# A change to a kernel

A Trainium2 kernel in raw Bass. Each change is traced through the code before it is run; then its result is given, and at the end why.

## The inputs

From the reference program:

~~~python
D_MODEL = 1024
BATCH = 1
SEQ = 256
DEPTH = 2
CHUNK = 64
D_FF = 4096
LN_EPS = 1e-5
NORM_EPS = 1e-6
H_A = 4
DK_A = 128
DV_A = 128
CONV_K = 4
A_QK = H_A * DK_A
A_V = H_A * DV_A
H_B = 4
D_B = 128
B_PREV = 8
REL_CLIP = 128
B_W = H_B * D_B
H_C = 8
HKV_C = 2
G_C = H_C // HKV_C
D_C = 64
WINDOW = 128
C_PREV = WINDOW // CHUNK
C_Q = H_C * D_C
C_KV = HKV_C * D_C
N_BRANCH = 3
IN_SPLITS = (A_QK, A_QK, A_V, H_A, H_A, A_V, B_W, B_W, B_W, C_Q, C_KV, C_KV)
D_IN = sum(IN_SPLITS)
N_EVEN = (DEPTH + 1) // 2
N_ODD = DEPTH // 2
EPS = 1e-6
ROPE_THETA = 10000.0
D_FF_2 = -(-(8 * D_MODEL) // (3 * 256)) * 256
CONV_WIDTH = D_MODEL // 2
POOL_WIDTH = D_MODEL - CONV_WIDTH
POOL_WINDOWS = (2, 4, 8, 16)
POOL_GROUP = POOL_WIDTH // len(POOL_WINDOWS)
SHORT_CONV_K = 3
EVEN_IN = 3 * CONV_WIDTH + POOL_WIDTH
HEAD_DIM = 64
NSA_WIDTH = D_MODEL // 2
NSA_HEADS = NSA_WIDTH // HEAD_DIM
NSA_KV_GROUPS = 2
GROUP_SIZE = NSA_HEADS // NSA_KV_GROUPS
KV_WIDTH = NSA_KV_GROUPS * HEAD_DIM
def setup_inputs(seed=0):
    out = dict(first_inputs(seed))
    for name, value in second_inputs(seed + 1).items():
        if name != "x":
            out[name + "_2"] = value
    return out
def setup_inputs(seed=0):
    import zlib
    import numpy as np
    out = dict(_drawn_inputs(seed))
    spreads = {}
    factors = {'b_in': 8.0,
     'a_log': 3.249,
     'gdn_norm_g': 8.0,
     'rel_bias': 8.0,
     'sinks': 8.0,
     'b_gate': 8.0,
     'q_norm_2': 8.0,
     'k_norm_2': 8.0,
     'cmp_pos_2': 6.027,
     'conf_dw_b_2': 7.311,
     'conf_ln_g_2': 4.925,
     'conf_ln_b_2': 8.0}
    for name, (base, spread) in spreads.items():
        noise = np.random.default_rng([zlib.crc32(name.encode()), seed]).standard_normal(out[name].shape)
        drawn = base * np.exp(spread * noise) if base else spread * noise
        out[name] = jnp.asarray(drawn.astype(out[name].dtype))
    for name, factor in factors.items():
        out[name] = (out[name] * factor).astype(out[name].dtype)
    return out
~~~

## The kernel

This version passes the check below. Parts that the changes do not touch are left out, as marked.

~~~python
from contextlib import ExitStack
import numpy as np
import concourse.bass as bass
from concourse import mybir
ALU = mybir.AluOpType
ACT = mybir.ActivationFunctionType
AX = mybir.AxisListType.X
F = mybir.dt.float32
R = mybir.dt.float32r
P = 128
T = 256
D = 1024
# ... lines 13 to 26 left out
C_CNT = C_SIN + 2 * 32
# ... lines 28 to 32 left out
    same = i // 64 == j // 64
# ... lines 34 to 59 left out
    for at, table in ((C_CM1, seen.astype(np.float32)), (C_CMB, np.where(seen, 0.0, NEG)),
                      (C_COS, np.cos(ang)), (C_SIN, np.sin(ang))):
# ... lines 62 to 67 left out
def tsl(t):
    return slice(t * P, t * P + P)
# ... lines 70 to 80 left out
    def up(self, *events, by=1):
        self.count += by
        for event in events:
            self.value[event] = self.count
        return self.handle, by
# ... lines 86 to 113 left out
        self.n, self.emptied, self.full = n, emptied, ("bank", use)
class Operand:
    def __init__(self, hi, lo, ready):
        self.hi, self.lo, self.ready = hi, lo, ready
class Unit:
    def __init__(self, n, src, hi, lo):
        self.n, self.nk, self.src, self.h, self.l = n, src.shape[1], src, hi, lo
        self.used = ("unit", n)
class Tiles:
    def __init__(self, nc, a, ctx):
        self.a = a
        def sb(name, shape, dt=F):
            return ctx.enter_context(nc.sbuf_tensor(name, shape, dt))
# ... lines 127 to 137 left out
        self.PS = ctx.enter_context(nc.psum_tensor("PS", [P, 8, 512], F))
# ... lines 139 to 142 left out
        ctx.enter_context(nc.sbuf_tensor("SCR", [P, room // 4], F))
        self.scratch = nc.dram_tensor("scratch", (4 * 384 + 2 * T * P,), F).ap()
        def at(kb, name, shape, dt=F):
# ... lines 146 to 152 left out
        self.cm = {n: self.CO[:, k * P:(k + 1) * P] for k, n in enumerate(CMAT)}
        self.ident = self.cm["ident"]
# ... lines 155 to 157 left out
        self.SX = at(93.5, "SX", [P, 512])
# ... lines 159 to 213 left out
        self.OTH, self.OTL = at(32, "OTH", [P, 8, T], R), at(40, "OTL", [P, 8, T], R)
# ... lines 215 to 220 left out
        self.VV = at(67.5, "VV", [P, 3, 2, P])
# ... lines 222 to 228 left out
        self.VCB = at(79.5, "VCB", [P, 4, 2, 64])
        self.QTT, self.KTT = at(0, "QTT", [P, 4, T]), at(4, "KTT", [P, 4, T])
# ... lines 231 to 235 left out
        self.PTC = at(81.5, "PTC", [P, 4, P])
# ... lines 237 to 239 left out
        self.GA = self.SX[:, 256:304].rearrange("p (t h k) -> p t h k", t=2, k=3)
# ... lines 241 to 280 left out
        self.small, self.small_loads = {}, []
        c = 0
        for n, (key, src) in enumerate(rows_):
# ... lines 284 to 293 left out
class Program:
    def __init__(self, e, k, s, counted):
        self.e, self.k, self.s, self.counted, self.passed = e, k, s, counted, {}
    def wait_ge(self, name, event):
        sig = self.s[name]
        value = sig.value[event] if self.counted else 0
        if self.passed.get(name, 0) < value:
            self.passed[name] = value
            self.e.wait_ge(sig.handle, value)
    def wait_each(self, events):
        for name, event in events:
            self.wait_ge(name, event)
    def nothing(self, *args):
        pass
    begin = load = cut = vectors = turn = turn_split = scale_x = load_gb = load_rg = store = nothing
# ... lines 309 to 315 stand in the diff
    gd_apply = gd_applied = gd_state = gd_new = gd_out = gd_update = gd_norm = nothing
    even_begin = pooled = mixed = convolved = even_values = channels = even_part = nothing
    odd_begin = load_w1 = odd_kv = odd_win = rotate = keys_out = windows = odd_gate = odd_up = clear_vcb = nothing
    conv_tap = conv_diag = conv_sum = paired = odd_q = cmp_hidden = cmp_turn = cmp_out = features = nothing
    cmp_norm = cmp_keys = cmp_scores = cmp_probs = cmp_probs_turn = odd_scores = odd_scale = odd_turn = odd_out = nothing
    conf_turn = conf_norm = conf_back = nothing
class TensorProgram(Program):
    def emptied(self, b):
        self.wait_each(b.emptied)
# ... lines 325 to 332 left out
    def vectors(self, g, b):
        k, r = self.k, self.k.staged[g][0]
        self.wait_ge(f"d_stage{g}", "landed")
        self.wait_ge("d_ident", "landed")
        self.emptied(b)
        self.e.transpose(k.PS[:, b.n, 0:r], k.STG[g][0:r, :], k.ident[0:r, 0:r]).then_inc(*self.s["mm"].up(b.full))
    def turn(self, b, srcs, ready):
        k = self.k
        self.emptied(b)
        self.wait_ge("d_ident", "landed")
        self.wait_each(ready)
        for n, src in enumerate(srcs):
# ... lines 345 to 398 left out
    def kv_swap(self, l, b):
        k = self.k
        self.wait_ge("proj_v", (l, "kc"))
        self.wait_ge("d_const", "landed")
        self.emptied(b)
# ... lines 404 to 416 stand in the diff
                    self.e.matmul(A.sv[:, n, tsl(kt)], k.YH[:, h, tsl(A.t - kt)], k.cm["flip"],
                                  start=False, stop=kt < A.t, skip_group_check=True)
                ins = self.e.matmul(A.sv[:, n, tsl(A.t)], k.ident, k.cm["pair"], start=False, stop=True,
                                    skip_group_check=True)
        ins.then_inc(*self.s["mm"].up(b.full))
    def att_turn(self, A, b):
        k = self.k
        self.wait_ge("att_v", (A.id, "p"))
        self.emptied(b)
        for i, (n, kt) in enumerate(A.blocks):
            ins = self.e.transpose(k.PS[:, b.n, tsl(i)], A.pv[:, n, tsl(kt)], k.ident)
        ins.then_inc(*self.s["mm"].up(b.full))
    def att_out(self, A, b):
        k = self.k
        self.wait_ge("att_a", (A.id, "pt"))
# ... lines 432 to 439 stand in the diff
        self.wait_ge("gdn_a", (l, "sq", pr))
        self.wait_ge("d_const", "landed")
        self.emptied(b)
        for jj in range(2):
            for t in range(2):
                c_, o_ = 8 * t + 2 * pr + jj, (2 * jj + t) * P
# ... lines 446 to 448 left out
    def turn_roots(self, l, b):
# ... lines 450 to 452 left out
        self.e.transpose(k.PS[0:16, b.n, 0:P], k.NR, k.ident).then_inc(*self.s["mm"].up(b.full))
    def norm(self, l, pr, b):
        k = self.k
        self.wait_ge("gdn_a", (l, "nt"))
        self.emptied(b)
        for jj in range(2):
            for t in range(2):
                c_, o_ = 8 * t + 2 * pr + jj, (2 * jj + t) * P
# ... lines 461 to 463 left out
    def gate_sums(self, l, t, b):
# ... lines 465 to 467 left out
        self.wait_ge("d_const", "landed")
# ... lines 469 to 515 left out
    def level_first(self, l, t, n, b):
        k = self.k
        self.wait_ge("gdn_g", (l, t, "ms", n))
        self.wait_ge("gdn_v", (l, t, "bb", n))
# ... lines 520 to 558 left out
    def gd_out(self, l, t, c, bo, b):
# ... lines 560 to 576 left out
        for h in range(4):
            o_ = k.PS[r, bo.n, tsl(h)]
# ... lines 579 to 582 left out
    def mixed(self, g, b):
        k = self.k
        self.wait_ge("d_pool", "landed")
# ... lines 586 to 589 left out
    def channels(self, t, b):
        k = self.k
        self.wait_ge("even_a", ("rv", t))
# ... lines 593 to 602 left out
        ins = self.e.matmul(k.PS[:, b.n, j * T:j * T + T], k.DG[n % 8], k.ZC[:, j, i:i + T], start=i == 0, stop=i == 30)
        ins.then_inc(*self.s["mm"].up(("dg", n), *([b.full] if j == 1 and i == 30 else [])))
    def paired(self, n, b):
        k = self.k
        self.wait_ge(f"d_pair{2 * n}", "landed")
        self.wait_ge(f"d_pair{2 * n + 1}", "landed")
# ... lines 609 to 621 left out
    def cmp_turn(self, b):
# ... lines 623 to 626 left out
        for n in range(2):
            for m in range(2):
                c0 = 64 * (2 * n + m)
# ... lines 630 to 643 left out
    def cmp_out(self, b):
        k = self.k
        self.wait_ge("odd_a", ("gh", 1, 1))
        self.wait_ge("d_w2", "landed")
        self.emptied(b)
        for n in range(2):
            for g in range(2):
                for m in range(2):
                    c0 = (2 * n + g) * 64
# ... lines 653 to 662 left out
    def cmp_scores(self, n, t, par, b):
# ... lines 664 to 668 left out
        for i in range(4):
            ins = self.e.matmul(k.PS[:, b.n, 32 * i:32 * i + 32], k.QTT[r, i, tsl(t)], k.KCT[r, i // 2, :],
                                start=True, stop=True)
        ins.then_inc(*self.s["mm"].up(b.full))
    def cmp_probs_turn(self, n, b):
        k = self.k
        self.wait_ge("odd_v", ("pcm", n))
# ... lines 676 to 693 stand in the diff
        self.emptied(b)
        for m, (x, n, kt) in enumerate(blocks):
            ins = self.e.transpose(k.PS[:, b.n, tsl(m)], I.pv[:, x, n, tsl(kt)], k.ident)
        ins.then_inc(*self.s["mm"].up(b.full))
    def odd_out(self, I, b):
        k = self.k
        t = I.t
# ... lines 701 to 717 stand in the diff
        for j in range(2):
            self.wait_ge("odd_a", ("za", j))
            self.wait_ge("odd_v", ("za", j + 2))
# ... lines 721 to 731 left out
class ScalarProgram(Program):
    def cut(self, u, by_pool):
# ... lines 734 to 738 left out
        self.e.activation(u.hi_out, raw, ACT.Copy).then_inc(*self.s["hi"].up(u.n))
    def turn_split(self, b, hi, lo, event):
        n = hi.shape[1]
        self.wait_ge("mm", b.full)
        self.e.activation(hi, self.k.PS[:, b.n, 0:n * P].rearrange("p (k n) -> p k n", k=n),
                          ACT.Copy).then_inc(*self.s["turn_hi"].up(event))
# ... lines 745 to 766 left out
    def softmax_start(self, A):
        k = self.k
        if A.sink is not None:
            self.wait_ge("att_v", (A.id, "es"))
            self.e.activation(A.es, A.es, ACT.Exp).then_inc(*self.s["att_a"].up((A.id, "es")))
        self.wait_ge("att_v", (A.id, "neg"))
        for h in range(len(A.hs)):
            ins = self.e.activation(A.pv[:, h, :], A.soft[:, h, :], ACT.Exp, bias=A.neg[:, h:h + 1], scale=A.scale,
                                    accum_out=A.sum[:, h:h + 1])
        ins.then_inc(*self.s["att_a"].up((A.id, "exp")))
    def att_turned(self, A, b):
# ... lines 778 to 787 stand in the diff
        self.e.activation(k.s2["BE"], k.BA[:, :, 0:4], ACT.Exp, scale=-1.0).then_inc(*self.s["gdn_a"].up((l, "be")))
        self.wait_ge(k.small_slot["a_log", l], "landed")
        self.e.activation(k.EA, k.small["a_log", l], ACT.Exp).then_inc(*self.s["gdn_a"].up((l, "ea")))
# ... lines 791 to 810 left out
        src = k.QX[:, 2 * pr:2 * pr + 2, :].rearrange("p a b -> p (a b)")
# ... lines 812 to 820 left out
    def turned_roots(self, l, b):
        k = self.k
        self.wait_ge("mm", b.full)
        self.e.activation(k.NT, k.PS[0:16, b.n, 0:P], ACT.Copy).then_inc(*self.s["gdn_a"].up((l, "nt")))
# ... lines 825 to 840 left out
    def gd_flipped(self, l, t, b1, b2):
        k = self.k
        self.wait_ge("mm", b1.full)
        self.e.activation(k.WF["LT"], k.PS[:, b1.n, :], ACT.Copy).then_inc(*self.s["gdn_a"].up((l, t, "lt")))
        self.wait_ge("mm", b2.full)
        self.e.activation(k.WF["AT"], k.PS[:, b2.n, :], ACT.Copy).then_inc(*self.s["gdn_a"].up((l, t, "at")))
    def level_mid(self, l, t, n, b):
        k = self.k
        self.wait_ge("mm", b.full)
        self.e.activation(k.WF["PW"], k.PS[:, b.n, :], ACT.Copy).then_inc(*self.s["gdn_a"].up((l, t, "pw", n)))
    def gd_applied(self, l, t, b1, b2):
        k = self.k
        self.wait_ge("mm", b1.full)
        self.e.activation(k.WF["UU"], k.PS[:, b1.n, :], ACT.Copy).then_inc(*self.s["gdn_a"].up((l, t, "uu")))
        self.wait_ge("mm", b2.full)
        self.e.activation(k.WF["WT"], k.PS[:, b2.n, :], ACT.Copy).then_inc(*self.s["gdn_a"].up((l, t, "wt")))
# ... lines 857 to 878 left out
    def even_values(self, t, b):
        k = self.k
        self.wait_ge("mm", b.full)
        self.e.activation(k.RV[:, t, :], k.PS[:, b.n, :], ACT.Copy).then_inc(*self.s["even_a"].up(("rv", t)))
    def channels(self, t, b):
# ... lines 884 to 886 left out
        self.e.activation(k.VP[:, :, 16 + t * P:16 + t * P + P], k.PS[:, b.n, :].rearrange("p (k n) -> p k n", k=4),
                          ACT.Copy).then_inc(*self.s["even_a"].up(("vp", t)))
    def even_part(self, part, j, b):
        k = self.k
        if part == 1:
            self.wait_ge("mm", b.full)
            self.e.activation(k.CG[:, j, :], k.PS[:, b.n, 0:T], ACT.Copy).then_inc(*self.s["even_a"].up(("cg", j)))
        if part == 0:
            self.wait_ge("even_v", ("y", j))
            self.e.activation(k.YTH[:, j, :], k.YC[:, j, :], ACT.Copy).then_inc(*self.s["even_a"].up(("yh", j)))
    def odd_kv(self, t, b):
        k = self.k
        pv = k.PS[:, b.n, :].rearrange("p (x g d) -> p x g d", x=4, d=64)
# ... lines 900 to 903 left out
        self.e.activation(k.VV[:, 0, t, :], k.PS[:, b.n, 384:512], ACT.Copy).then_inc(*self.s["odd_a"].up(("kv", t)))
# ... lines 905 to 942 left out
    def cmp_turn(self, b):
        k = self.k
        self.wait_ge("mm", b.full)
        for n in range(2):
            for m in range(2):
                c0 = 64 * (2 * n + m)
# ... lines 949 to 971 left out
    def cmp_keys(self, b):
        k = self.k
        self.wait_ge("mm", b.full)
        self.e.activation(k.KCT, k.PS[:, b.n, 0:256].rearrange("p (g n) -> p g n", g=2)[:, :, 0:32],
                          ACT.Copy).then_inc(*self.s["odd_a"].up("kct"))
# ... lines 977 to 983 left out
    def cmp_probs_turn(self, n, b):
        k = self.k
        self.wait_ge("mm", b.full)
        self.e.activation(k.PTC[:, n, :], k.PS[:, b.n, 0:P], ACT.Copy).then_inc(*self.s["odd_a"].up(("ptc", n)))
    def odd_turn(self, I, i, blocks, b):
        k = self.k
        c0 = i * 512
        self.wait_ge("mm", b.full)
        self.e.activation(I.pt[:, c0:c0 + 512], k.PS[:, b.n, :], ACT.Copy).then_inc(*self.s["odd_a"].up((I.id, "pt", i)))
# ... lines 993 to 999 left out
    def conf_back(self, t, b):
# ... lines 1001 to 1007 left out
        self.e.activation(k.OTH[:, 4:8, tsl(t)], k.ZS[:, :, tsl(t)], ACT.Copy).then_inc(*self.s["turn_hi"].up(("conf", t)))
class VectorProgram(Program):
# ... lines 1010 to 1013 left out
    def cut(self, u, by_pool):
# ... lines 1015 to 1017 left out
        self.wait_ge("hi", u.n)
        self.e.tensor_tensor(u.lo_out, raw, u.hi_out.bitcast(F), ALU.subtract).then_inc(*self.s["lo"].up(u.n))
    def vectors(self, g, b):
        k = self.k
        r, c0 = k.staged[g]
        self.wait_ge("mm", b.full)
        self.e.tensor_copy(k.VEC[:, c0:c0 + r], k.PS[:, b.n, 0:r]).then_inc(*self.s["vec"].up(g))
    def turn_split(self, b, hi, lo, event):
        n = hi.shape[1]
        self.wait_ge("turn_hi", event)
        self.e.tensor_tensor(lo, self.k.PS[:, b.n, 0:n * P].rearrange("p (k n) -> p k n", k=n), hi.bitcast(F),
                             ALU.subtract).then_inc(*self.s["turn_lo"].up(event))
    def residual(self, seq, half, t, b, scale, x_ready):
        k = self.k
        xs = k.X[:, t, half * 512:half * 512 + 512]
# ... lines 1033 to 1082 left out
    def key_query(self, l, part, j, b):
# ... lines 1084 to 1086 left out
        self.e.tensor_scalar(k.QK[:, 4 * part + j, :], k.PS[:, b.n, 0:T], k.vec[("qb", "kb")[part], l][:, j:j + 1],
                             128.0 ** -0.5 if part == 0 else 1.0, ALU.add,
                             ALU.mult).then_inc(*self.s["proj_v"].up((l, "qk", 4 * part + j)))
# ... lines 1090 to 1108 left out
    def z_inputs(self, l, t, bz, bo):
        k = self.k
        self.wait_ge("mm", bz.full)
        self.wait_ge("d_bias0", (l, "za"))
        self.e.tensor_tensor(k.Z[:, t, :], k.PS[:, bz.n, :], k.GB[:, 0, 8:520],
# ... lines 1114 to 1128 stand in the diff
        self.e.tensor_reduce(A.max, A.soft, AX, ALU.max).then_inc(*self.s["att_v"].up((A.id, "max")))
        if A.sink is not None:
            self.wait_ge("att_v", (A.id, "max"))
            self.wait_ge(self.k.small_slot["sinks", A.l], "landed")
            self.e.scalar_tensor_tensor(out=A.max, in0=A.max, scalar=A.scale, in1=A.sink, op0=ALU.mult,
                                        op1=ALU.max).then_inc(*self.s["att_v"].up((A.id, "max2")))
            self.wait_ge("att_v", (A.id, "max2"))
            self.e.tensor_scalar(A.neg, A.max, -1.0, None, ALU.mult).then_inc(*self.s["att_v"].up((A.id, "neg")))
            self.e.tensor_tensor(A.es, A.sink, A.max, ALU.subtract).then_inc(*self.s["att_v"].up((A.id, "es")))
        else:
            self.wait_ge("att_v", (A.id, "max"))
            self.e.tensor_scalar(A.neg, A.max, -A.scale, None,
                                 ALU.mult).then_inc(*self.s["att_v"].up((A.id, "neg")))
    def softmax_end(self, A):
        self.wait_ge("att_a", (A.id, "exp"))
        if A.sink is not None:
            self.e.tensor_tensor(A.sum, A.sum, A.es, ALU.add).then_inc(*self.s["att_v"].up((A.id, "sum")))
            self.wait_ge("att_v", (A.id, "sum"))
        self.e.reciprocal(A.rc, A.sum).then_inc(*self.s["att_v"].up((A.id, "rc")))
# ... lines 1148 to 1157 stand in the diff
        up = self.s["gdn_v"].up
        self.wait_ge("gdn_a", (l, "be"))
        self.e.tensor_scalar(sc["BE"], sc["BE"], 1.0, None, ALU.add).then_inc(*up((l, "be1")))
# ... lines 1161 to 1163 left out
        self.wait_ge(k.small_slot["dt_bias", l], "landed")
# ... lines 1165 to 1212 left out
        src = k.QX[:, 2 * pr:2 * pr + 2, :].rearrange("p a b -> p (a b)")
# ... lines 1214 to 1262 left out
    def gd_base(self, l, t):
# ... lines 1264 to 1268 left out
        self.e.scalar_tensor_tensor(out=k.W["BB"], in0=k.W["BB"], scalar=-1.0, in1=heads(k.ident, 4), op0=ALU.mult,
                                    op1=ALU.add).then_inc(*self.s["gdn_v"].up((l, t, "bb", 0)))
        self.wait_ge("gdn_a", (l, t, "lt"))
        self.e.tensor_tensor(k.W["BT"], k.W["LT"], heads(k.cm["t1"], 4),
                             ALU.mult).then_inc(*self.s["gdn_v"].up((l, t, "t0")))
        self.wait_ge("gdn_v", (l, t, "t0"))
        self.e.scalar_tensor_tensor(out=k.W["BT"], in0=k.W["BT"], scalar=-1.0, in1=heads(k.ident, 4), op0=ALU.mult,
                                    op1=ALU.add).then_inc(*self.s["gdn_v"].up((l, t, "bt", 0)))
    def level_add(self, l, t, n, b1, b2):
        k = self.k
        if b1 is not None:
            self.wait_ge("mm", b1.full)
            self.e.scalar_tensor_tensor(out=k.WF["BB"], in0=k.PS[:, b1.n, :], scalar=-1.0, in1=k.WF["BB"], op0=ALU.mult,
                                        op1=ALU.add).then_inc(*self.s["gdn_v"].up((l, t, "bb", n + 1)))
# ... lines 1283 to 1334 left out
        hs = slice(half * 512, half * 512 + 512)
# ... lines 1336 to 1341 left out
        hs = slice(half * 512, half * 512 + 512)
# ... lines 1343 to 1349 left out
    def pooled(self, g):
# ... lines 1351 to 1363 left out
        c0 = C_CNT + 16 * g
# ... lines 1365 to 1393 left out
        src = k.PS[:, b.n, 0:T]
# ... lines 1395 to 1406 left out
    def rotate(self, kind, t, h0, h1, normed, free):
        k = self.k
        up = self.s["odd_v"].up
# ... lines 1410 to 1425 left out
        self.wait_ge("d_const", "landed")
# ... lines 1427 to 1458 left out
        src = bass.AP(base_.tensor, base_.offset, [list(base_.ap[0]), [1, 16], [P, 2], [8, 15]])
# ... lines 1460 to 1462 left out
        self.e.tensor_tensor(k.FB[n][:, :, :, 0:15], src, po, ALU.add).then_inc(*self.s["odd_v"].up(("fb", n)))
    def cmp_norm(self, b):
        k = self.k
        up = self.s["odd_v"].up
# ... lines 1467 to 1475 left out
        self.wait_ge(k.small_slot["k_norm"], "landed")
        self.e.tensor_tensor(kn, kn, heads(k.small["k_norm"][:, 128:192], 2), ALU.mult).then_inc(*up("kn1"))
        self.wait_ge("odd_v", "kn1")
        self.e.tensor_copy(k.KCN[:, :, 1, :], kn).then_inc(*up("kcn"))
    def cmp_scores(self, n, t, par, b):
# ... lines 1481 to 1483 left out
        self.wait_ge("d_const", "landed")
# ... lines 1485 to 1488 left out
        self.e.tensor_reduce(m_, v, AX, ALU.max).then_inc(*self.s["odd_v"].up(("cmax", n)))
        self.wait_ge("odd_v", ("cmax", n))
        self.e.tensor_scalar(m_, m_, -0.125, None, ALU.mult).then_inc(*self.s["odd_v"].up(("cneg", n)))
    def cmp_probs(self, n, t, par):
        k = self.k
        up = self.s["odd_v"].up
        v, su = k.PCMS[n % 2], k.SX[:, 148 + 8 * (n % 2):152 + 8 * (n % 2)]
        self.wait_ge("odd_a", ("cexp", n))
        self.e.tensor_tensor(v, v, heads(k.CO[:, C_CM1 + 32 * t:C_CM1 + 32 * t + 32], 4), ALU.mult).then_inc(*up(("cm", n)))
        self.wait_ge("odd_v", ("cm", n))
# ... lines 1499 to 1505 left out
        self.e.tensor_tensor(su, su, k.GA[:, t, par:8:2, 0], ALU.mult).then_inc(*up(("cgate", n)))
        self.wait_ge("odd_v", ("cgate", n))
        self.e.tensor_tensor(v, v, over(su, 32), ALU.mult).then_inc(*up(("pcm", n)))
    def odd_scale(self, I, i):
        k = self.k
        A = I.views[i]
# ... lines 1512 to 1518 stand in the diff
    def conf_norm(self, t):
        pass
    def conf_turn(self, t, b):
        k = self.k
        o = 44 + 8 * t
        up = self.s["odd_v"].up
# ... lines 1525 to 1533 left out
    def conf_back(self, t, b):
        k = self.k
        self.wait_ge("turn_hi", ("conf", t))
        self.e.tensor_tensor(k.OTL[:, 4:8, tsl(t)], k.ZS[:, :, tsl(t)], k.OTH[:, 4:8, tsl(t)].bitcast(F),
                             ALU.subtract).then_inc(*self.s["turn_lo"].up(("conf", t)))
class GpsimdProgram(Program):
    def begin(self):
        k = self.k
        self.e.dma_start(k.CO[:, P:], k.a["consts"][:, P:]).then_inc(*self.s["d_const"].up("landed", by=16))
        for n, key, dst, src in k.small_loads:
            self.e.dma_start(dst, src).then_inc(*self.s[f"d_small{n}"].up("landed", by=16))
        for g, dst, src in k.stage_loads:
            self.e.dma_start(dst, src).then_inc(*self.s[f"d_stage{g}"].up("landed", by=16))
    def cut(self, u, by_pool):
# ... lines 1548 to 1550 left out
        self.wait_ge("hi", u.n)
        self.e.tensor_tensor(u.lo_out, raw, u.hi_out.bitcast(F), ALU.subtract).then_inc(*self.s["lo_p"].up(u.n))
# ... lines 1553 to 1564 left out
    def rel_begin(self, l, free):
# ... lines 1566 to 1569 left out
        self.e.tensor_copy(k.RBX[:, 256:384], bcast(k.RBX[:, 255:256], 4, 128)).then_inc(*self.s["rel_g"].up((l, "rows")))
        self.wait_ge("rel_g", (l, "rows"))
# ... lines 1572 to 1584 left out
    def z_gate(self, l, t):
# ... lines 1586 to 1588 left out
        self.wait_ge(k.small_slot["norm_g", l], "landed")
        self.e.tensor_tensor(zv, zv, heads(k.small["norm_g", l], 4), ALU.mult).then_inc(*self.s["gdn_g"].up((l, "z", t)))
# ... lines 1591 to 1620 left out
    def even_begin(self):
        k = self.k
        self.e.dma_start(k.PWT, k.a["pool_w_2"][0].rearrange("g c d -> c g d")).then_inc(*self.s["d_pool"].up("landed", by=16))
# ... lines 1624 to 1633 left out
    def odd_begin(self):
# ... lines 1635 to 1639 left out
        self.wait_ge(k.small_slot["q_norm"], "landed")
        self.wait_ge(k.small_slot["k_norm"], "landed")
# ... lines 1642 to 1644 left out
    def rotate(self, kind, t, h0, h1, normed, free):
# ... lines 1646 to 1648 left out
        self.wait_ge("d_const", "landed")
# ... lines 1650 to 1658 left out
        for n, src in ((0, k.RO[t][:, 12:14, :].rearrange("p g d -> p (g d)")), (1, k.VV[:, 2, t, :])):
# ... lines 1660 to 1662 left out
    def windows(self):
        k = self.k
        for n in range(4):
            self.wait_ge(f"d_tok{n}", "landed")
# ... lines 1667 to 1677 left out
    def clear_vcb(self):
        self.wait_ge("odd_v", ("zc", 3))
        self.e.memset(self.k.VCB, 0.0).then_inc(*self.s["odd_g"].up("vcb0"))
# ... lines 1681 to 1688 left out
class SyncProgram(Program):
    def begin(self):
        k = self.k
        for t in range(2):
            self.e.dma_start(k.X[:, t, :], k.a["x"][0, tsl(t), :]).then_inc(*self.s[f"d_x{t}"].up("landed", by=16))
        self.e.dma_start(k.ident, k.a["consts"][:, 0:P]).then_inc(*self.s["d_ident"].up("landed", by=16))
# ... lines 1695 to 1704 left out
class Attention:
    def __init__(self, id, t, hs, nk, pv, at, scale):
        self.id, self.t, self.hs, self.nk, self.pv, self.scale = id, t, hs, nk, pv, scale
        self.sink = None
        self.max, self.neg, self.sum, self.rc, self.es = (at[:, 4 * n:4 * n + len(hs)] for n in range(5))
# ... lines 1710 to 1722 stand in the diff
    for _ in gen:
        pass
class Walk:
# ... lines 1726 to 1768 left out
    def bank(self):
        n, emptied = self.banks.pop(0)
        self.uses += 1
        return Bank(n, self.uses, emptied)
    def drop(self, b, *events):
        self.banks.append((b.n, list(events)))
# ... lines 1775 to 1778 left out
    def turn_hl(self, src, nkt, t, hi, lo, kt0, ready):
        events = []
        for g0 in range(0, nkt, 4):
# ... lines 1782 to 1784 left out
            event = ("turn", self.turns)
# ... lines 1786 to 1829 left out
    def rows(self, w, nk, c0, parts, x, order=None, first_n=2, last_n=2):
        wide = max(off + width for off, width, _ in parts)
        k0s = order or list(range(0, nk, KU))
        nu, g = len(k0s), 0
        if nu <= max(first_n, last_n):
            sizes = [nu]
        else:
            mid = nu - first_n - last_n
            sizes = [first_n] + [2] * (mid // 2) + [1] * (mid % 2) + [last_n]
        for size in sizes:
            held = [(k0, self.take(wsrc(w, k0, min(KU, nk - k0), c0, wide))) for k0 in k0s[g:g + size]]
            for t in range(2):
                for m, (k0, u) in enumerate(held):
                    if m == len(held) - 1 - t * (len(held) - 1):
                        self.late()
                    self.e.rows_part(u, k0, t, parts, x, g == 0 and m == 0, g + m == nu - 1)
                    if t == 1:
                        self.free(u)
                    yield
            g += size
# ... lines 1850 to 1856 left out
    def out_rows(self, w, nk, x, scale, ln, order=None):
# ... lines 1858 to 1916 left out
    def pipeline(self, gens, fill, each):
        live = []
        gens = list(gens)
        while gens or live:
            new = [gens.pop(0)] if gens else []
            keep = []
            for n, g in enumerate(new + live):
                if n == len(new + live) - 1:
                    fill(each)
                try:
                    next(g)
                    keep.append(g)
                except StopIteration:
                    pass
            live = [g for g in keep if g not in new] + new
# ... lines 1932 to 1946 stand in the diff
        if A.kind == "b":
            self.drop(b, ("att_a", (A.id, "exp")))
        e.att_scale(A)
        yield
        b = self.bank()
        e.att_turn(A, b)
        e.att_turned(A, b)
        self.drop(b, ("att_a", (A.id, "pt")))
# ... lines 1955 to 1961 stand in the diff
    def attention_b(self, l, n, t, hs):
        k = self.k
        A = Attention(("b", l, n), t, hs, (t + 1) * P, None, k.SX[:, 24 * n:24 * n + 24], 1.0)
        A.kind, A.l = "b", l
        A.pv = k.PP[n % 2][:, 0:len(hs) * A.nk].rearrange("p (h n) -> p h n", h=len(hs))
        A.pt = k.PT[n % 2]
        A.q = lambda h: k.QK[:, h, tsl(t)]
        A.keys = lambda h: k.QK[:, 4 + h, 0:A.nk]
# ... lines 1970 to 1976 stand in the diff
        nh = len(hs)
        A = Attention(("c", l, n), t, hs, (t + 1) * P, None, k.SX[:, 24 * (n % 5):24 * (n % 5) + 24], 0.125)
        A.kind, A.l = "c", l
        A.pv = k.PP[n % 2][:, 0:nh * A.nk].rearrange("p (h n) -> p h n", h=nh)
        A.pt = k.PT[n % 2]
        A.q = lambda h: k.QC[64 * (h % 2):64 * (h % 2) + 64, h // 2, tsl(t)]
# ... lines 1983 to 1991 stand in the diff
        w_in = a["w_in"][l]
        e.rel_begin(l, self.gb)
        bks = [self.bank(), self.bank()]
        run(self.rows(w_in, 8, 3080, [(0, 512, bks)], self.x, first_n=4))
# ... lines 1996 to 1998 left out
        for part, c0 in enumerate((2056, 2568)):
# ... lines 2000 to 2004 left out
        bks = [self.bank() for _ in range(4)]
# ... lines 2006 to 2075 left out
                if todo:
                    todo.pop(0)()
        done = {"b": [], "c": []}
# ... lines 2079 to 2086 stand in the diff
        def branch(i, n, x):
            for half in range(2):
                g = [self.bank(), self.bank()]
                yield from self.rows(a["w_gate"][l], 8, n * D + half * 512, [(0, 512, g)], self.x)
# ... lines 2091 to 2221 left out
        bks = [self.bank(), self.bank()]
        run(self.rows(w, 8, 1536, [(0, 512, bks)], self.x, first_n=4))
# ... lines 2224 to 2232 left out
        for part in (1, 2, 0):
# ... lines 2234 to 2245 left out
    def mixer_odd(self):
        k, e = self.k, self.e
        w = self.a["w_in_odd_2"][0]
        parts = [(n, c) for n in range(2) for c in range(4)]
# ... lines 2250 to 2272 left out
        def project(c0, wd, first_n=2):
# ... lines 2274 to 2276 left out
        bks = project(512, 512, 4)
# ... lines 2278 to 2281 left out
        bks = project(1024, 280)
# ... lines 2283 to 2288 left out
        def keys(t):
            rotate("k", t, 8, 14, 12)
            e.keys_out(t)
        early = [lambda: keys(0), lambda: keys(1), e.windows]
        for part, c0 in ((1, 1816), (0, 1304)):
# ... lines 2294 to 2307 left out
        bks = [self.bank(), self.bank()]
        for n, _ in enumerate(self.rows(w, 8, 0, [(0, 512, bks)], self.x)):
# ... lines 2310 to 2344 left out
        def compressed(n):
            t, par = n // 2, n % 2
# ... lines 2347 to 2353 left out
            e.cmp_probs_turn(n, b)
            self.drop(b, ("odd_a", ("ptc", n)))
            yield
# ... lines 2357 to 2367 stand in the diff
                o = 24 * (2 * (n % 3) + i)
                A = Attention((I.id, i), t, list(range(nh)), I.nk,
                              I.pv[:, i] if t else I.pv.rearrange("p x h n -> p (x h) n"), k.SX[:, o:o + 24], 0.125)
                A.xs = (i,) if t else (0, 1)
                A.soft, A.soft_ready = k.PS[:, b.n, :].rearrange("p (h n) -> p h n", h=nh), [("mm", b.full)]
                I.views.append(A)
            for A in I.views:
                e.softmax_start(A)
            taps(3)
            for i, A in enumerate(I.views):
                e.softmax_end(A)
                self.drop(bb[i], ("att_a", (A.id, "exp")))
                e.odd_scale(I, i)
            yield
            yield
            for i in range(len(I.views)):
                b = self.bank()
                blocks = [(x, h, kt) for x in I.views[i].xs for h in range(2) for kt in range(t + 1)]
                e.odd_turn(I, i, blocks, b)
                self.drop(b, ("odd_a", (I.id, "pt", i)))
# ... lines 2388 to 2394 stand in the diff
        def conformer(t):
            if t == 0:
                taps(31)
# ... lines 2398 to 2402 left out
            yield
            b = self.bank()
            e.conf_back(t, b)
# ... lines 2406 to 2413 stand in the diff
        run(self.out_rows(self.a["w_out_odd_2"][0], 8, o, 1.0, False, [4, 6, 0, 2]))
    def all(self, out):
        a, e = self.a, self.e
        e.begin()
        self.x_done = [[("d_x0", "landed")], [("d_x1", "landed")]]
# ... lines 2419 to 2443 left out
def build(nc, a, out):
    with ExitStack() as ctx:
# ... lines 2446 to 2460 left out
        block = ctx.enter_context(nc.Block())
        @block.sync
        def _(e):
            Walk(SyncProgram(e, k, s, True), k, units()).all(out)
        @block.gpsimd
        def _(e):
            Walk(GpsimdProgram(e, k, s, True), k, units()).all(out)
        @block.scalar
        def _(e):
            Walk(ScalarProgram(e, k, s, True), k, units()).all(out)
        @block.vector
        def _(e):
            Walk(VectorProgram(e, k, s, True), k, units()).all(out)
        @block.tensor
        def _(e):
# ... lines 2476 to 2497 left out
~~~

## The check

Each version is built for the chip and then run in the instruction-level simulator with its race detector on. The run must end, and the outputs must be finite and agree with the reference within bounds. A version can fail by a data race, a semaphore race, a deadlock, NaN or inf, wrong values, a read of memory that it has not written, or a refusal by the build. The simulator fills memory that was never written with NaN and refuses most reads of bytes that still belong to an earlier tile.

## Change 1, to the kernel above

~~~diff
--- before.py
+++ after.py
@@ -309,7 +309,7 @@
     rows_part = cols_part = kv_part = residual = keep_stats = norm_finish = rms_stats = nothing
     silu_gate = hidden = rel_begin = value_b = key_query = query_c = kv_out = kv_swap = kv_swapped = nothing
     decays = z_gate = z_inputs = conv_in = conv_silu = square = sums = roots = turn_roots = turned_roots = norm = nothing
-    scores = alibi = softmax_start = softmax_end = att_scale = att_turn = att_turned = att_out = split_out = nothing
+    scores = scores_c = alibi = softmax_start = softmax_end = att_scale = att_turn = att_turned = att_out = split_out = nothing
     gate_bias = gate = branch_out = branch_a_out = gate_a = nothing
     spread = gate_sums = gate_summed = gd_grow = gd_decay = gd_turn = gd_scaled = gd_products = gd_lower = nothing
     gd_flip = gd_flipped = gd_base = level_mask = level_first = level_mid = level_second = level_add = nothing
@@ -404,13 +404,21 @@
         self.e.matmul(k.PS[0:64, b.n, 0:T], k.ident[:, 64:128], k.KC[:, 0, :], start=True, stop=True)
         self.e.matmul(k.PS[64:128, b.n, 0:T], k.ident[:, 0:64], k.KC[:, 0, :],
                       start=True, stop=True).then_inc(*self.s["mm"].up(b.full))
-    def scores(self, A, b):
-        k = self.k
-        self.emptied(b)
+    def scores_c(self, A, bks):
+        for b in bks:
+            self.emptied(b)
         self.wait_each(A.qk_ready)
         self.wait_ge("d_const", "landed")
         for n, h in enumerate(A.hs):
-            ins = self.e.matmul(A.sv[:, n, :], A.q(h), A.keys(h), start=True, stop=A.kind == "c", skip_group_check=True)
+            ins = self.e.matmul(A.sv[n], A.q(h), A.keys(h), start=True, stop=True)
+        ins.then_inc(*self.s["mm"].up(bks[0].full, bks[1].full))
+    def scores(self, A, b):
+        k = self.k
+        self.emptied(b)
+        self.wait_each(A.qk_ready)
+        self.wait_ge("d_const", "landed")
+        for n, h in enumerate(A.hs):
+            ins = self.e.matmul(A.sv[:, n, :], A.q(h), A.keys(h), start=True, stop=False, skip_group_check=True)
             if A.kind == "b":
                 self.wait_ge("d_hankel", A.l)
                 for kt in range(A.t + 1):
@@ -432,8 +440,8 @@
         self.wait_each(A.v_ready)
         self.emptied(b)
         for i, (n, kt) in enumerate(A.blocks):
-            ins = self.e.matmul(k.PS[A.r:A.r + A.m, b.n, tsl(n)], A.v(A.hs[n], kt), A.pt[:, tsl(i)],
-                                start=kt == 0, stop=kt == A.t)
+            ins = self.e.matmul(A.out(b, n), A.v(A.hs[n], kt), A.pt[:, tsl(i)], start=kt == 0, stop=kt == A.t,
+                                skip_group_check=True)
         ins.then_inc(*self.s["mm"].up(b.full))
     def sums(self, l, pr, b):
         k = self.k
@@ -676,18 +684,22 @@
         self.emptied(b)
         self.e.transpose(k.PS[:, b.n, 0:P], k.PCMS[n % 2].rearrange("p h n -> p (h n)"),
                          k.ident).then_inc(*self.s["mm"].up(b.full))
-    def odd_scores(self, I, x, b):
+    def odd_scores(self, I, bb):
         k = self.k
         t, nk = I.t, I.nk
         self.wait_ge("odd_a", ("qkt", "q", 1))
         self.wait_ge("odd_a", ("qkt", "k", 1))
-        self.emptied(b)
-        for n, h in enumerate(I.hs):
-            o_ = k.PS[:, b.n, I.col(x, n):I.col(x, n) + nk]
-            self.e.matmul(o_, k.QTT[I.rows, h // 2, tsl(t)], k.KTT[I.rows, 2 * x + h // 4, 0:nk],
-                          start=True, stop=t == 1, skip_group_check=True)
-            ins = self.e.matmul(o_[:, tsl(t)], k.ident, k.cm["causal"], start=False, stop=True, skip_group_check=True)
-        ins.then_inc(*self.s["mm"].up((I.id, "scores", x), *([b.full] if t == 1 or x == 1 else [])))
+        for b in bb:
+            self.emptied(b)
+        order = [(0, 0), (1, 1), (0, 1), (1, 0)]
+        for x, n in order:
+            h = I.hs[n]
+            self.e.matmul(I.score(bb, x, n), k.QTT[I.rows(h), h // 2, tsl(t)], k.KTT[I.rows(h), 2 * x + h // 4, 0:nk],
+                          start=True, stop=False, skip_group_check=True)
+        for x, n in order:
+            ins = self.e.matmul(I.score(bb, x, n)[:, tsl(t)], k.ident, k.cm["causal"], start=False, stop=True,
+                                skip_group_check=True)
+        ins.then_inc(*self.s["mm"].up(*[b.full for b in bb]))
     def odd_turn(self, I, i, blocks, b):
         k = self.k
         self.wait_ge("odd_v", (I.id, "p", len(I.views) - 1))
@@ -701,17 +713,17 @@
         self.wait_ge("odd_a", (I.id, "pt", t))
         self.wait_ge("odd_a", ("vv", 1))
         self.emptied(b)
+        for x in range(2):
+            for kt in range(t + 1):
+                for n, h in enumerate(I.hs):
+                    c0 = (x * 2 * (t + 1) + n * (t + 1) + kt) * P
+                    self.e.matmul(I.out(b, n), k.VV[:, x, kt, 64 * (h // 4):64 * (h // 4) + 64], I.pt[:, c0:c0 + P],
+                                  start=x == 0 and kt == 0 and (t == 1 or n == 0), stop=False, skip_group_check=True)
+        self.wait_ge("odd_a", ("vcb", 3))
         for n, h in enumerate(I.hs):
-            o_ = k.PS[I.rows, b.n, tsl(n)]
-            g = h // 4
-            for x in range(2):
-                for kt in range(t + 1):
-                    c0 = (x * 2 * (t + 1) + n * (t + 1) + kt) * P
-                    self.e.matmul(o_, k.VV[:, x, kt, 64 * g:64 * g + 64], I.pt[:, c0:c0 + P],
-                                  start=x == 0 and kt == 0, stop=False)
-            self.wait_ge("odd_a", ("ptc", I.cmp))
-            self.wait_ge("odd_a", ("vcb", 3))
-            ins = self.e.matmul(o_, k.VCB[:, h // 2, g, :], k.PTC[:, I.cmp, :], start=False, stop=True)
+            self.wait_ge("odd_a", ("ptc", 2 * t + h % 2))
+            ins = self.e.matmul(I.out(b, n), k.VCB[:, h // 2, h // 4, :], k.PTC[:, 2 * t + h % 2, :], start=False, stop=True,
+                                skip_group_check=True)
         ins.then_inc(*self.s["mm"].up(b.full))
     def conf_turn(self, t, b):
         k = self.k
@@ -778,10 +790,10 @@
         n = len(A.blocks) * P
         self.wait_ge("mm", b.full)
         self.e.activation(A.pt[:, 0:n], self.k.PS[:, b.n, 0:n], ACT.Copy).then_inc(*self.s["att_a"].up((A.id, "pt")))
-    def split_out(self, event, b, r, m, nt, t0, t, hi, lo):
-        src = self.k.PS[r:r + m, b.n, 0:nt * P].rearrange("p (k n) -> p k n", k=nt)
-        self.wait_ge("mm", b.full)
-        self.e.activation(hi[r:r + m, t0:t0 + nt, tsl(t)], src, ACT.Copy).then_inc(*self.s["turn_hi"].up(event))
+    def split_out(self, event, b, nt, t0, t, hi, lo, rows=slice(0, P)):
+        src = self.k.PS[rows, b.n, 0:nt * P].rearrange("p (k n) -> p k n", k=nt)
+        self.wait_ge("mm", b.full)
+        self.e.activation(hi[rows, t0:t0 + nt, tsl(t)], src, ACT.Copy).then_inc(*self.s["turn_hi"].up(event))
     def decays(self, l):
         k = self.k
         self.wait_ge("proj_v", (l, "ba", 1))
@@ -1114,15 +1126,15 @@
                              ALU.add).then_inc(*self.s["proj_v"].up((l, "z", t)))
         self.e.tensor_tensor(k.BA[:, t, :], k.PS[:, bo.n, 0:8], k.GB[:, 0, 0:8],
                              ALU.add).then_inc(*self.s["proj_v"].up((l, "ba", t)))
-    def alibi(self, A, b):
+    def alibi(self, A, bks):
         k = self.k
         a0 = CMAT.index("ali1") * P
         al = k.CO[:, a0:a0 + 2 * P] if A.t else k.CO[:, a0 + P:a0 + 2 * P]
-        self.wait_ge("mm", b.full)
+        self.wait_ge("mm", bks[1].full)
         self.wait_ge("d_const", "landed")
         for n, h in enumerate(A.hs):
             ins = self.e.scalar_tensor_tensor(out=A.soft[:, n, :], in0=al, scalar=-8.0 * 2.0 ** -(h + 1),
-                                              in1=A.sv[:, n, :], op0=ALU.mult, op1=ALU.add)
+                                              in1=A.sv[n], op0=ALU.mult, op1=ALU.add)
         ins.then_inc(*self.s["att_v"].up((A.id, "ali")))
     def softmax_start(self, A):
         self.wait_each(A.soft_ready)
@@ -1148,10 +1160,10 @@
     def att_scale(self, A):
         self.wait_ge("att_v", (A.id, "rc"))
         self.e.tensor_tensor(A.pv, A.pv, over(A.rc, A.nk), ALU.mult).then_inc(*self.s["att_v"].up((A.id, "p")))
-    def split_out(self, event, b, r, m, nt, t0, t, hi, lo):
-        src = self.k.PS[r:r + m, b.n, 0:nt * P].rearrange("p (k n) -> p k n", k=nt)
+    def split_out(self, event, b, nt, t0, t, hi, lo, rows=slice(0, P)):
+        src = self.k.PS[rows, b.n, 0:nt * P].rearrange("p (k n) -> p k n", k=nt)
         self.wait_ge("turn_hi", event)
-        self.e.tensor_tensor(lo[r:r + m, t0:t0 + nt, tsl(t)], src, hi[r:r + m, t0:t0 + nt, tsl(t)].bitcast(F),
+        self.e.tensor_tensor(lo[rows, t0:t0 + nt, tsl(t)], src, hi[rows, t0:t0 + nt, tsl(t)].bitcast(F),
                              ALU.subtract).then_inc(*self.s["turn_lo"].up(event))
     def decays(self, l):
         k, sc, s2 = self.k, self.k.sc, self.k.s2
@@ -1512,7 +1524,7 @@
         for x in A.xs:
             rv = A.rc[:, 2 * x:2 * x + 2] if I.t == 0 else A.rc
             self.wait_ge("att_v", (A.id, "rc"))
-            self.e.tensor_tensor(rv, rv, k.GA[:, I.t, I.hs[0]:I.hs[0] + 3:2, 1 + x],
+            self.e.tensor_tensor(rv, rv, k.GA[:, I.t, I.hs[0]:I.hs[1] + 1:I.hs[1] - I.hs[0], 1 + x],
                                  ALU.mult).then_inc(*self.s["odd_v"].up((I.id, "rc", i, x)))
         self.wait_ge("odd_v", (I.id, "rc", i, A.xs[-1]))
         self.e.tensor_tensor(A.pv, A.pv, over(A.rc, I.nk), ALU.mult).then_inc(*self.s["odd_v"].up((I.id, "p", i)))
@@ -1710,13 +1722,16 @@
 class Item:
     def __init__(self, k, n, t, hs):
         self.id, self.t, self.hs, self.nk = ("odd", n), t, hs, (t + 1) * P
-        self.par = hs[0] % 2
-        self.rows = slice(64 * self.par, 64 * self.par + 64)
-        self.cmp = 2 * t + self.par
+        self.k = k
         self.pv = k.PA[n % 3][:, 0:4 * self.nk].rearrange("p (x h n) -> p x h n", x=2, h=2)
         self.pt = k.PB[n % 2]
-    def col(self, x, n):
-        return (0 if self.t else 2 * x * P) + n * self.nk
+    def rows(self, h):
+        return slice(64 * (h % 2), 64 * (h % 2) + 64)
+    def score(self, bb, x, n):
+        c0 = n * self.nk if self.t else (2 * x + n) * P
+        return self.k.PS[:, bb[x if self.t else 0].n, c0:c0 + self.nk]
+    def out(self, b, n):
+        return self.k.PS[self.rows(self.hs[n]), b.n, tsl(0 if self.t else n)]
 def wsrc(w, k0, nk, c0, nc_):
     return w[k0 * P:(k0 + nk) * P, c0:c0 + nc_].rearrange("(k p) n -> p k n", p=P)
 def run(gen):
@@ -1932,15 +1947,19 @@
     def attention(self, A, n, hi, lo, done):
         k, e = self.k, self.e
         nh = len(A.hs)
-        b = self.bank()
-        A.sv = k.PS[:, b.n, 0:nh * A.nk].rearrange("p (h n) -> p h n", h=nh)
-        e.scores(A, b)
         if A.kind == "c":
+            bks = [self.bank(), self.bank()]
+            A.sv = [k.PS[:, bks[i % 2].n, i // 2 * A.nk:i // 2 * A.nk + A.nk] for i in range(nh)]
+            e.scores_c(A, bks)
             A.soft = k.SC[n % 2][:, 0:nh * A.nk].rearrange("p (h n) -> p h n", h=nh)
             A.soft_ready = [("att_v", (A.id, "ali"))]
-            e.alibi(A, b)
-            self.drop(b, ("att_v", (A.id, "ali")))
+            e.alibi(A, bks)
+            for b in bks:
+                self.drop(b, ("att_v", (A.id, "ali")))
         else:
+            b = self.bank()
+            A.sv = k.PS[:, b.n, 0:nh * A.nk].rearrange("p (h n) -> p h n", h=nh)
+            e.scores(A, b)
             A.soft, A.soft_ready = A.sv, [("mm", b.full)]
         e.softmax_start(A)
         e.softmax_end(A)
@@ -1955,7 +1974,7 @@
         yield
         b = self.bank()
         e.att_out(A, b)
-        e.split_out(A.id, b, A.r, A.m, nh, A.t0, A.t, hi, lo)
+        e.split_out(A.id, b, A.nt, A.t0, A.t, hi, lo)
         self.drop(b, ("turn_lo", A.id))
         done.append(("turn_lo", A.id))
         yield
@@ -1970,7 +1989,8 @@
         A.v = lambda h, kt: k.VB[:, kt, tsl(h)]
         A.qk_ready, A.v_ready = [("proj_v", (l, "qk", 7))], [("proj_v", (l, "vb", 1))]
         A.blocks = [(i, kt) for i in range(len(hs)) for kt in range(t + 1)]
-        A.r, A.m, A.t0 = 0, P, hs[0]
+        A.out = lambda b, i: k.PS[:, b.n, tsl(i)]
+        A.nt, A.t0 = len(hs), hs[0]
         return A
     def attention_c(self, l, n, t, hs):
         k = self.k
@@ -1983,9 +2003,10 @@
         A.keys = lambda h: k.KC[64 * (h % 2):64 * (h % 2) + 64, 0 if h // 4 == h % 2 else 1, 0:A.nk]
         A.v = lambda h, kt: k.VC[:, kt, (h // 4) * 64:(h // 4) * 64 + 64]
         A.qk_ready, A.v_ready = [("proj_v", (l, "kc2"))], [("proj_v", (l, "vc", 1))]
-        A.blocks = [(i, kt) for i in range(nh) for kt in range(t + 1)]
-        A.sink = k.small["sinks", l][:, hs[0]:hs[0] + 2 * nh - 1:2]
-        A.r, A.m, A.t0 = 64 * (hs[0] % 2), 64, hs[0] // 2
+        A.blocks = [(i, kt) for kt in range(t + 1) for i in range(nh)]
+        A.sink = k.small["sinks", l][:, hs[0]:hs[0] + nh]
+        A.out = lambda b, i: k.PS[64 * (i % 2):64 * (i % 2) + 64, b.n, tsl(i // 2)]
+        A.nt, A.t0 = nh // 2, hs[0] // 2
         return A
     def mixer1(self, l):
         k, e, a = self.k, self.e, self.a
@@ -2079,8 +2100,8 @@
         gens = [self.attention(self.attention_b(l, n, t, hs), n, *k.OH["b"], done["b"])
                 for n, (t, hs) in enumerate([(0, [0, 1, 2, 3]), (1, [0, 1]), (1, [2, 3])])]
         gens += [self.attention(self.attention_c(l, n + 3, t, hs), n + 3, *k.OH["c"], done["c"])
-                 for n, (t, hs) in enumerate([(0, [0, 2, 4, 6]), (0, [1, 3, 5, 7]), (1, [0, 2]), (1, [4, 6]),
-                                              (1, [1, 3]), (1, [5, 7])])]
+                 for n, (t, hs) in enumerate([(0, [0, 1, 2, 3]), (0, [4, 5, 6, 7]), (1, [0, 1]), (1, [2, 3]),
+                                              (1, [4, 5]), (1, [6, 7])])]
         self.pipeline(gens, fill, 1)
         while not state["spent"]:
             fill(1)
@@ -2357,11 +2378,8 @@
         done = {0: [], 1: []}
         def item(n, t, hs):
             I = Item(k, n, t, hs)
-            bb = []
-            for x in range(2):
-                if t == 1 or x == 0:
-                    bb.append(self.bank())
-                e.odd_scores(I, x, bb[-1])
+            bb = [self.bank() for _ in range(t + 1)]
+            e.odd_scores(I, bb)
             I.views = []
             for i, b in enumerate(bb):
                 nh = 2 if t else 4
@@ -2388,7 +2406,7 @@
             yield
             b = self.bank()
             e.odd_out(I, b)
-            e.split_out(I.id, b, 64 * I.par, 64, 2, hs[0] // 2, t, k.OTH, k.OTL)
+            e.split_out(I.id, b, 1 if t else 2, hs[0] // 2, t, k.OTH, k.OTL, slice(0, P) if t else I.rows(hs[0]))
             self.drop(b, ("turn_lo", I.id))
             done[t].append(("turn_lo", I.id))
             yield
@@ -2406,8 +2424,8 @@
             self.drop(b, ("odd_a", ("zs", t)))
             yield
         small = [compressed(n) for n in range(4)]
-        big = [item(n, t, hs) for n, (t, hs) in enumerate((t, hs) for t in range(2)
-                                                          for hs in ([0, 2], [4, 6], [1, 3], [5, 7]))]
+        big = [item(n, t, hs) for n, (t, hs) in enumerate(
+            [(0, [0, 2]), (0, [4, 6]), (0, [1, 3]), (0, [5, 7]), (1, [0, 1]), (1, [2, 3]), (1, [4, 5]), (1, [6, 7])])]
         self.pipeline([small[0], big[0], small[1], big[1], small[2], big[2], small[3]] + big[3:7]
                       + [conformer(0), conformer(1)] + big[7:], fill, 7)
         o = Operand(k.OTH, k.OTL, lambda kt, t: done[t] if kt < 4 else [("turn_lo", ("conf", t))])
~~~

### Trace

1. The hunks, in order.
   - `nothing` list: `scores_c` becomes a no-op for the other engines.
   - Tensor `scores_c`/`scores`: kind "c" gets its own method over two banks. `scores` uses `stop=False`.
   - Tensor `att_out`: the output comes from `A.out(b, n)`.
   - Tensor `odd_scores`: both x and both n in one call over `bb`. Four score matmuls come first, then four causal matmuls, and one `mm` increment names all banks.
   - Tensor `odd_out`: loop order x, kt, n, a new start condition, then the compressed matmuls.
   - Scalar and Vector `split_out`: signature `nt`, `rows`.
   - `alibi`: takes `bks`, waits `bks[1].full`, reads `A.sv[n]`.
   - `odd_scale`: the GA slice uses a general step.
   - `Item`: `rows(h)`, `score`, `out` replace `rows`, `cmp`, `col`.
   - `attention`: two banks for c, one for b. `attention_b`/`attention_c`: `out`, `nt`, block order, sink slice.
   - `mixer1` head lists, `item` banks, `split_out` call, `big` head lists.

2. `scores_c`, first item t=0, hs=[0,1,2,3], nk=128. `A.sv[i]` is bank i%2, columns (i//2)*128. Heads 0 and 2 use rows 0-63 and bank 0; heads 1 and 3 use rows 64-127 and bank 1. Could two row tiles meet in one bank? No, because parity selects the bank and every `hs` starts even. For t=1, hs=[6,7]: one 256-column product per bank. Each matmul is `start=True, stop=True` and nothing accumulates later, so a second start in bank 0 clears bits but not data. Closed.

3. `up(bks[0].full, bks[1].full)` gives both events the same count, on the last matmul. `alibi` waits on it, and matmuls complete in issue order by the Trainium skill (TensorE, Part 3), so both banks are ready. Both are dropped on the `"ali"` event, which comes after all of `alibi`'s reads. The number of banks free while `fill` holds some rests partly on omitted lines of `Walk`. The demand there rises by one, and both banks return before the first yield.

4. `att_out` for c, t=1: blocks are (0,0),(1,0),(0,1),(1,1). `A.out` for i=0 is partitions 0-63, for i=1 partitions 64-127, both columns 0-127. Does the start of i=1 erase the bits of i=0? The zero region is bank × written quadrants, by the Trainium skill's PSUM page. The quadrants are 0,1 and 2,3, so (0,1) still accumulates onto (0,0). For t=0 every block is both first and last. `att_turn` writes `tsl(i)` in the same block order, so `A.pt[:, tsl(i)]` matches. Closed.

5. `split_out` for c: hs=[4,5,6,7] gives nt=2, t0=2 and partitions 0-127, so head h lands in tile h//2 at partition 64*(h%2), where the old call put it. The sink slice `hs[0]:hs[0]+nh` follows head order. Kind b keeps nt=len(hs). Closed.

6. `odd_scores`, t=0, hs=[0,2]. `bb` holds one bank. `I.score` gives columns (2x+n)*128, so (0,0) is 0-127, (0,1) is 128-255, (1,0) is 256-383, (1,1) is 384-511, all in that bank and on all 128 partitions (the stationary operand `k.QTT[..., tsl(t)]` has 128 columns). The four score matmuls all carry `start=True, stop=False`, and the causal ones follow in a second loop with `start=False`. What do the written bits hold at that point?
   - After (0,0): bits set on 0-127.
   - After (1,1), start: the whole bank is cleared, bits set on 384-511.
   - After (0,1), start: cleared, bits set on 128-255.
   - After (1,0), start: cleared, bits set on 256-383 only.
   - Causal (0,0), `start=False`: the bits on 0-127 are clear, so the mask overwrites the scores. The same happens to (1,1) and (0,1).
   - Causal (1,0): the bits are set, so it adds properly.
   Three of the four score blocks become the bare causal mask.
   The removed code issued each causal matmul right after its own score matmul, before the next start, so the bits were still set there.

7. Same method, t=1, hs=[0,1], two banks, `bb[x]`, columns n*256 to n*256+255. Bank x=0 receives start (0,0), then start (0,1), which clears the bits of (0,0). Bank x=1 receives (1,1), then (1,0), which clears those of (1,1). Causal (0,0) on `[:, tsl(1)]`, columns 128-255 of bank 0, finds clear bits and overwrites; causal (1,1) does likewise at 384-511 of bank 1. The first key half keeps its scores, the second loses them. `skip_group_check=True` changes no bits. Nothing printed memsets or reseeds these regions.

8. Could row tiles collide in that order at t=1? The sequence is rows 0-63/bank 0, rows 64-127/bank 1, rows 64-127/bank 0, rows 0-63/bank 1. Neighbours either share a row tile or write different banks. The third follows the second on one row tile, and the second completes after the first. No overlap in one bank is shown, though the Trainium skill does not say how the simulator judges it.

9. `odd_out`, t=0: only n=0, x=0, kt=0 starts. It clears the bank on its two quadrants, and n=1 then overwrites at its own columns and accumulates later. At t=1, n=0 and n=1 write different quadrants, each with its own start. The index `(x*2*(t+1)+n*(t+1)+kt)*P` matches the `blocks` order of `odd_turn`. The compressed part waits `("ptc", 2*t+h%2)`. For `big[4]`, both ptc 2 and 3 come from `small[2]` and `small[3]`, which enter the pipeline before it. Closed.

10. `odd_scale`: [0,1] gives slice 0:2:1, [5,7] gives 5:8:2; two gates each. The `split_out` call at t=1 uses nt=1 and all 128 partitions, both halves written by n=0 and n=1; at t=0, nt=2 and the parity half. All bytes read are written. Closed.

11. Does the fault of steps 6 and 7 reach the output as finite and large? The causal constant is added unscaled in the passing code and the score columns stay written, so no NaN arises. A row of bare mask gives equal weight to every visible key, where real scores are peaked (`q_norm_2` and `k_norm_2` are scaled by 8). The probabilities go through `odd_scale`, `odd_turn`, `odd_out` and `out_rows` into the result, for all eight heads in at least one branch.

12. Weighing: the bit clearing at `t=0` is certain on every schedule, since its score matmuls share one row tile and their writes land in issue order. No race, deadlock or unwritten read was found, and the bank count under `fill` is a lesser unknown. The forecast is wrong finite values from `odd_scores`, where later starts in a bank make causal matmuls overwrite scores.

Verdict before the run: it gives wrong values (chance of passing: 4 in 100).

### Result

The version failed with a data race.

~~~text
PsumBankConflict: PSUM bank conflict (core 0): PE WRITE(PS) and the earlier PE WRITE(PS) both use PSUM bank 2, partitions 0-31, and nothing orders them: the earlier instruction is PE instruction #10343 and engine PE is only synchronized with PE instructions through #10322. PSUM collision: two Tensor Engine matmuls from different row tiles (stationary operands at SBUF partitions 0 and 64, tiling mode 64x128) write the same PSUM bank quadrant (partitions 0-127 and 0-127) without ordering. The PE array runs different row tiles of one tiling mode concurrently; on trn2 this is NRT error 1004 (PSUM_COLLISION) at 4 or more fp32 columns per matmul and silently wrong sums at 1-2 columns.
Prior Instruction I-20907 :  PE Matmult wait:S[s_att_a]>=51 out=[dt.float32@PS_set+1024:[[4096, 128], [1, 256]]] in=[dt.float32@KTT_146_set:[[1024, 64], [1, 256]], dt.float32@QTT_145_set+128:[[1024, 64], [1, 128]]] start_tensor_calc=True stop_tensor_calc=False tile_size=(64, 128) tile_position=(0, 0) 
Current Instruction I-20909 :  PE Matmult out=[dt.float32@PS_set+1280:[[4096, 128], [1, 256]]] in=[dt.float32@KTT_146_set+65536:[[1024, 64], [1, 256]], dt.float32@QTT_145_set+65664:[[1024, 64], [1, 128]]] start_tensor_calc=True stop_tensor_calc=False tile_size=(64, 128) tile_position=(64, 0) 
~~~

## Trying a fix

The message puts both writes in bank 2. I-20907 writes columns 0-255 from partitions 0-63, and I-20909 writes columns 256-511 from partitions 64-127. They are the `t=1` products (0,0) and (0,1). `score` picks the bank by `x`, but the new head pairs mix parities, so one bank receives both row tiles. Step 8 compared neighbours only: (1,1) orders (0,1) after itself, not after (0,0). A repair needs one bank per parity at `t=1`, with the view's probabilities and gates following; restoring head lists would discard the pairing. Steps 6 and 7 hold too: repeated `start=True` clears written bits before the causal pass, at both `t`. Only the first score in each bank may start. `scores_c` already banks by parity.

~~~diff
--- before.py
+++ after.py
@@ -696,5 +696,5 @@
             h = I.hs[n]
             self.e.matmul(I.score(bb, x, n), k.QTT[I.rows(h), h // 2, tsl(t)], k.KTT[I.rows(h), 2 * x + h // 4, 0:nk],
-                          start=True, stop=False, skip_group_check=True)
+                          start=(x, n) in order[:len(bb)], stop=False, skip_group_check=True)
         for x, n in order:
             ins = self.e.matmul(I.score(bb, x, n)[:, tsl(t)], k.ident, k.cm["causal"], start=False, stop=True,
@@ -1525,6 +1525,6 @@
             rv = A.rc[:, 2 * x:2 * x + 2] if I.t == 0 else A.rc
             self.wait_ge("att_v", (A.id, "rc"))
-            self.e.tensor_tensor(rv, rv, k.GA[:, I.t, I.hs[0]:I.hs[1] + 1:I.hs[1] - I.hs[0], 1 + x],
-                                 ALU.mult).then_inc(*self.s["odd_v"].up((I.id, "rc", i, x)))
+            ga = k.GA[:, 1, I.hs[i], 1:3] if I.t else k.GA[:, 0, I.hs[0]:I.hs[1] + 1:I.hs[1] - I.hs[0], 1 + x]
+            self.e.tensor_tensor(rv, rv, ga, ALU.mult).then_inc(*self.s["odd_v"].up((I.id, "rc", i, x)))
         self.wait_ge("odd_v", (I.id, "rc", i, A.xs[-1]))
         self.e.tensor_tensor(A.pv, A.pv, over(A.rc, I.nk), ALU.mult).then_inc(*self.s["odd_v"].up((I.id, "p", i)))
@@ -1729,6 +1729,6 @@
         return slice(64 * (h % 2), 64 * (h % 2) + 64)
     def score(self, bb, x, n):
-        c0 = n * self.nk if self.t else (2 * x + n) * P
-        return self.k.PS[:, bb[x if self.t else 0].n, c0:c0 + self.nk]
+        c0 = x * self.nk if self.t else (2 * x + n) * P
+        return self.k.PS[:, bb[n if self.t else 0].n, c0:c0 + self.nk]
     def out(self, b, n):
         return self.k.PS[self.rows(self.hs[n]), b.n, tsl(0 if self.t else n)]
@@ -2386,5 +2386,5 @@
                 o = 24 * (2 * (n % 3) + i)
                 A = Attention((I.id, i), t, list(range(nh)), I.nk,
-                              I.pv[:, i] if t else I.pv.rearrange("p x h n -> p (x h) n"), k.SX[:, o:o + 24], 0.125)
+                              I.pv[:, :, i, :] if t else I.pv.rearrange("p x h n -> p (x h) n"), k.SX[:, o:o + 24], 0.125)
                 A.xs = (i,) if t else (0, 1)
                 A.soft, A.soft_ready = k.PS[:, b.n, :].rearrange("p (h n) -> p h n", h=nh), [("mm", b.full)]
~~~

At `t=1` bank `n` now sees one row tile until the full-height causal matmuls. The first score in each bank clears it, later scores overwrite clear columns, and the causal pass adds to all of them. View `i` becomes head `i` with both `x`, so its probabilities are strided and its gates are `1:3`; `odd_turn` waits for both views and keeps its order. The risks are an interleaved `PA` access judged too coarsely, or a later fault the stop hid. Both look small. Chance of passing: 86 in 100.

The patched version passed the check.

The run confirms that the four hunks together pass; none was tested alone, and the patched version was not run on a chip. The patch cures both faults, keeps the parity pairing and the grouped causal pass, and adds no wait. "A repair needs one bank per parity" is too strong: a wait between the two row tiles would also order them. "Only the first score in each bank may start" holds for this grouped order; a causal matmul placed straight after its own score allows later starts. No other printed place needs mending.

## Why change 1 failed

The deciding rule is in the PSUM page and the message: different row tiles may not write one bank at the same time, and software must order them. Before the change each item held heads of one parity, so its scores used one row tile.

The second rule, from the PSUM page, is that a start clears the written bits of the whole bank on the quadrants written, and a matmul without it overwrites where they are clear. Before, each causal matmul followed its own score before another start.

On the chip the PSUM page measured error 1004 at 4 or more fp32 columns; here there are 256. Whether the intervening (1,1) would in practice space the two apart is not run. The cleared bits would spoil the values anyway.

The trace in hindsight. Step 8 failed. It looked at the right sequence but tested neighbours only, and closed the question with "the second completes after the first". Sharing a row tile does not make (0,1) wait until (1,1) has completed, so the order of completion does not show that (0,0) has finished when (0,1) starts. The TensorE page has row tiles running concurrently, and the PSUM page asks for synchronization. Listing the row tiles per bank from `I.rows(h)` and `score` would have shown rows 0-63 and 64-127 both in bank `bb[0]`, with no wait between. Step 12 then said no race was found.

Steps 6 and 7 found a second fault, real by the PSUM page. No run shows it, because the race stopped the first run. The patched version does not have it: the first score in each bank starts, the later ones overwrite clear columns, and every causal matmul finds set bits.

To carry over. When matmuls on different row tiles, such as operands at partitions 0 and 64, are reordered or given new banks, list the row tiles that write each quadrant of each PSUM bank, over all pairs and not only neighbours. Where two of one tiling mode meet, require a wait or an explicit drain between them, or move one to another bank or quadrant. List the starts too: none may fall between the matmuls of another group that still accumulates in the same bank and quadrant. Completion in program order does not order two row tiles' writes.
